# A change to a kernel

A Trainium2 kernel in Tile. Each change is traced through the code before it is run; then its result is given, and at the end why.

## The inputs

From the reference program:

~~~python
D_MODEL = 1024
BATCH = 1
SEQ = 256
DEPTH = 2
DEC_BATCH = 8
DEC_SEQ = 16
PAST_LEN = 128
CHUNK = 64
N_EVEN = (DEPTH + 1) // 2
N_ODD = DEPTH // 2
SC_WIDTH = D_MODEL // 2
SC_CONV = 3
FOX_HEADS = 8
HEAD_DIM = 64
FOX_WIDTH = FOX_HEADS * HEAD_DIM
Q_BLOCK = 128
EVEN_IN = 3 * SC_WIDTH + 3 * FOX_WIDTH + FOX_HEADS
FORGET_BIAS_INIT = 3.0
D_INNER = 2 * D_MODEL
SSM_HEAD_DIM = 64
SSM_HEADS = D_INNER // SSM_HEAD_DIM
SSM_GROUPS = 4
D_STATE = 128
SSM_CONV = 4
CONV_DIM = D_INNER + 2 * SSM_GROUPS * D_STATE
ODD_IN = D_INNER + CONV_DIM + SSM_HEADS
D_FF = 2816
FFN_CONV = 3
EPS = 1e-6
RESID_SCALE = (2 * DEPTH) ** -0.5
kernel_name = 'hybrid_stream_shortconv_fox_ssd_convffn'
~~~

The reference program's inputs, by name, type and shape:

~~~text
x_prompt: float32 [1, 256, 1024]
x_sample: float32 [8, 16, 1024]
cache_fox_k: float32 [1, 8, 128, 8, 64]
cache_fox_v: float32 [1, 8, 128, 8, 64]
cache_fox_logf: float32 [1, 8, 128, 8]
state_sconv: float32 [1, 8, 2, 512]
state_ssm_conv: float32 [1, 8, 3, 3072]
state_ssm: float32 [1, 8, 32, 64, 128]
state_ffn_conv: float32 [2, 8, 2, 2816]
norm_mix: float32 [2, 1024]
norm_ffn: float32 [2, 1024]
w_in_even: float32 [1, 1024, 3080]
conv_a_w: float32 [1, 3, 512]
q_norm: float32 [1, 64]
k_norm: float32 [1, 64]
b_forget: float32 [1, 8]
w_out_even: float32 [1, 1024, 1024]
w_in_odd: float32 [1, 1024, 5152]
ssm_conv_w: float32 [1, 4, 3072]
ssm_conv_b: float32 [1, 3072]
dt_bias: float32 [1, 32]
a_log: float32 [1, 32]
d_skip: float32 [1, 32]
ssm_norm: float32 [1, 2048]
w_out_odd: float32 [1, 2048, 1024]
w_up: float32 [2, 1024, 5632]
ffn_conv_w: float32 [2, 3, 2816]
ffn_conv_b: float32 [2, 2816]
w_down: float32 [2, 2816, 1024]
~~~

## The kernel

This version passes the check below. Parts that the changes do not touch are left out, as marked.

~~~python
from contextlib import ExitStack
import numpy as np
import concourse.bacc as bacc
import concourse.bass as bass
import concourse.tile as tile
from concourse import mybir
from concourse.bass_utils import run_bass_kernel_spmd
F32 = mybir.dt.float32
F32R = mybir.dt.float32r
I32 = mybir.dt.int32
AF = mybir.ActivationFunctionType
ALU = mybir.AluOpType
AX = mybir.AxisListType
PSUM = bass.MemoryType.PSUM
P = 128
NT = 384
KT = 8
NB, LB = 8, 16
NF = 22
# ... lines 20 to 26 stand in the diff
for _n, _w in _COLS:
# ... lines 28 to 34 stand in the diff
    NCST += _w
def _constants():
    c = np.zeros((P, NCST), np.float32)
    i = np.arange(P)
    k, q = i[:, None], i[None, :]
    same = (k // LB) == (q // LB)
    def put(name, a):
        o, w = CCOL[name]
        c[: a.shape[0], o:o + w] = a
    put("ident", np.eye(P))
    put("T", k <= q)
    put("Ts", (k <= q) & same)
    put("U", k > q)
    put("Us", (k > q) & same)
    put("Tj", (i % LB)[:, None] <= np.arange(LB)[None, :])
# ... lines 50 to 57 stand in the diff
    return np.asarray(v).reshape(-1, P).T
def _pack(x):
    x = {k: np.asarray(v) for k, v in x.items()}
    a = {}
    tok = np.concatenate([x["x_prompt"][0], x["x_sample"].reshape(NB * LB, -1)], 0)
    a["x"] = tok.T.reshape(KT, P, NT)
    blocks = []
    def fm(w, cols, kts=None):
        n = w.shape[0] // P
        for c in cols:
            for kt in (range(n) if kts is None else kts):
                blocks.append(w[kt * P:(kt + 1) * P, c:c + P])
    def tm(w, c):
        for kt in range(w.shape[0] // P):
            blocks.append(w[kt * P:(kt + 1) * P, c:c + 512])
# ... lines 73 to 99 left out
    w = np.concatenate(blocks, 1)
    a["w"] = w.reshape(P, -1, RC).transpose(1, 0, 2)
    def small(w):
        return w.reshape(KT, P, -1).transpose(1, 0, 2).reshape(P, -1)
    a["wsm"] = np.concatenate([small(x["w_in_even"][0][:, 3072:]), small(x["w_in_odd"][0][:, 5120:])], 1)
    prm = np.zeros((P, NPRM), np.float32)
    def put(name, arr, off=0):
        o = COL[name] + off
        prm[:, o:o + arr.shape[1]] = arr
    for l in range(2):
        put("g_mix", _cols(x["norm_mix"][l]), 8 * l)
        put("g_ffn", _cols(x["norm_ffn"][l]), 8 * l)
        for t in range(3):
            put("cvf", _cols(x["ffn_conv_w"][l, t]), (3 * l + t) * NF)
        put("cvfb", _cols(x["ffn_conv_b"][l]), l * NF)
    for t in range(3):
        put("cva", _cols(x["conv_a_w"][0, t]), 4 * t)
    for t in range(4):
        put("cvs", _cols(x["ssm_conv_w"][0, t]), 24 * t)
    put("cvsb", _cols(x["ssm_conv_b"][0]))
    put("qg", np.tile(x["q_norm"][0], 2)[:, None])
    def row(v):
        return np.broadcast_to(np.asarray(v)[None, :], (P, len(v)))
    put("bf", row(x["b_forget"][0]))
    put("dtb", row(x["dt_bias"][0]))
    put("alog", row(x["a_log"][0]))
    put("dsk", row(x["d_skip"][0]))
    a["prm"] = prm
    a["cst"] = _constants()
    a["krow"] = row(np.tile(x["k_norm"][0], 8))
# ... lines 130 to 135 left out
    a["st_ffn"] = np.stack([state(x["state_ffn_conv"][l], NF) for l in range(2)])
    ck = x["cache_fox_k"][0].reshape(NB, P, 4, P)
    a["kc"] = ck.transpose(0, 3, 2, 1)
    a["vc"] = x["cache_fox_v"][0].reshape(NB, P, 512)
    a["lfc"] = x["cache_fox_logf"][0].transpose(2, 0, 1)
    a["h0"] = x["state_ssm"][0].reshape(NB, 4, 512, P).transpose(0, 1, 3, 2)
    return {k: np.ascontiguousarray(v) for k, v in a.items()}
_OUT = {
    "o_y": (KT, P, NT), "o_k": (3, P, 512), "o_v": (3, P, 512), "o_lf": (P, 3, 8),
    "o_sc": (P, 4, 18), "o_sm": (P, 24, 27), "o_ff": (2, P, NF, 18),
    "o_hp": (4, P, 512), "o_hs": (NB, 4, P, 512),
}
def _unpack(r):
    tok = r["o_y"].reshape(1024, NT).T
    y_p, y_s = tok[:256].reshape(1, 256, 1024), tok[256:].reshape(NB, LB, 1024)
    def split(t, n):
        t = t.reshape(NT, 8, n)
        return t[:256].reshape(1, 1, 256, 8, n), t[256:].reshape(1, NB, LB, 8, n)
# ... lines 154 to 157 left out
    def conv(t, w):
        f = t.transpose(1, 0, 2).reshape(-1, 9 * w)
        return f[:, :w].T[None], f[:, w:].reshape(-1, NB, w).transpose(1, 2, 0)
    psc, ssc = conv(r["o_sc"], 2)
    psm, ssm = conv(r["o_sm"], 3)
    pf, sf = zip(*[conv(r["o_ff"][l], 2) for l in range(2)])
    hp = r["o_hp"].transpose(0, 2, 1).reshape(1, 1, 32, 64, P)
    hs = r["o_hs"].transpose(0, 1, 3, 2).reshape(1, NB, 32, 64, P)
    out = (y_p, y_s, pk, pv, plf, psc[None], psm[None], hp, np.stack(pf),
           sk, sv, slf, ssc[None], ssm[None], hs, np.stack(sf))
    return tuple(np.ascontiguousarray(o) for o in out)
def build(nc, tc, d, stop=None):
# ... lines 170 to 176 stand in the diff
    aux = ctx.enter_context(tc.tile_pool(name="aux", bufs=4, space=PSUM))
    def pmm(name):
        return mm.tile([P, 512], F32, tag="mm", name=name)
    def paux(name):
        return aux.tile([P, 512], F32, tag="aux", name=name)
    X = cp.tile([P, KT, NT], F32, name="X")
    prm = cp.tile([P, NPRM], F32, name="prm")
    cst = cp.tile([P, NCST], F32, name="cst")
    nc.sync.dma_start(out=prm, in_=d["prm"])
    for kt in range(KT):
        nc.sync.dma_start(out=X[:, kt, :], in_=d["x"][kt])
    nc.scalar.dma_start(out=cst, in_=d["cst"])
    def C(name, n=P):
        o, w = CCOL[name]
        return cst[:n, o:o + w]
    def prc(name, i):
        o = COL[name] + i
        return prm[:, o:o + 1]
    def prr(name, n):
        return prm[:, COL[name]:COL[name] + n]
    ident = C("ident")
    identR = cp.tile([P, P], F32R, name="identR")
    V.tensor_copy(identR, ident)
    causR = cp.tile([P, P], F32R, name="causR")
# ... lines 201 to 206 stand in the diff
    acc = cp.tile([P, NT], F32, name="acc")
    def f32(ap):
        return ap.bitcast(F32)
    def tt(out, a, b, op, eng=None):
        (eng or V).tensor_tensor(out=out, in0=a, in1=b, op=op)
    def stt(out, a, s, b, op0, op1):
        V.scalar_tensor_tensor(out=out, in0=a, scalar=s, in1=b, op0=op0, op1=op1)
    def act(out, a, f, **kw):
        S.activation(out, a, f, **kw)
    def rsqrt(out, x, n, tag):
        yi = tiny.tile([P, n], I32, tag=tag + "i", name=tag + "i")
        V.tensor_scalar(out=yi, in0=x.bitcast(I32), scalar1=1, scalar2=None, op0=ALU.logical_shift_right)
        ym = tiny.tile([P, n], I32, tag=tag + "m", name=tag + "m")
        V.tensor_scalar(out=ym, in0=yi, scalar1=-1.0, scalar2=float(0x5F3759DF), op0=ALU.mult, op1=ALU.add)
        y = f32(ym[:, :])
        for i in range(3):
            a = tiny.tile([P, n], F32, tag=tag + "a", name=tag + "a")
            tt(a, y, y, ALU.mult)
            b = tiny.tile([P, n], F32, tag=tag + "b", name=tag + "b")
            stt(b, a, -0.5, x, ALU.mult, ALU.mult)
            o = out if i == 2 else tiny.tile([P, n], F32, tag=tag + "o", name=tag + "o")
            stt(o, b, 1.5, y, ALU.add, ALU.mult)
            y = o
    def log1pexp(x, n):
        def t(tag, bufs=1):
            return tiny.tile([P, n], F32, tag="l" + tag, name="l" + tag, bufs=bufs)
# ... lines 233 to 237 left out
        V.tensor_scalar_add(den, u, 2.0)
        rz = t("r")
        V.reciprocal(rz, den)
# ... lines 241 to 245 left out
        V.tensor_scalar_mul(p, z2, 1.0 / 17.0)
        for c in (15.0, 13.0, 11.0, 9.0, 7.0, 5.0, 3.0):
            p2 = t("p", 2)
            stt(p2, p, 1.0 / c, z2, ALU.add, ALU.mult)
            p = p2
        w = t("u")
        stt(w, p, 1.0, z, ALU.add, ALU.mult)
        return w
    class Weights:
        def __init__(self):
            self.tiles, self.made, self.raw, self.pos = {}, 0, None, 0
            self.total = d["w"].shape[0] * (RC // WC)
        def make(self):
# ... lines 259 to 262 left out
            h = t % (RC // WC)
            if h == 0:
                self.raw = wraw.tile([P, RC], F32, tag="raw", name="raw")
                nc.sync.dma_start(out=self.raw, in_=d["w"][t // (RC // WC)])
            src = self.raw[:, h * WC:(h + 1) * WC]
# ... lines 268 to 282 left out
        T.matmul(out, lhsT=ah, rhs=bh, start=start, stop=False)
        T.matmul(out, lhsT=ah, rhs=bl, start=False, stop=False)
        T.matmul(out, lhsT=al, rhs=bh, start=False, stop=stop)
    def fm_group(ps, mh, ml, kts, start=True, stop=True):
        kts = list(kts)
        for i, kt in enumerate(kts):
            wh, wl = W.take()
            three(ps[:, :NT], wh, wl, mh[:, kt, :], ml[:, kt, :],
                  start and i == 0, stop and i == len(kts) - 1)
    def tm_group(name):
        ps = [pmm(f"{name}{b}") for b in range(3)]
        for kt in range(KT):
            wh, wl = W.take(512)
            for b in range(3):
                o = slice(b * P, (b + 1) * P)
                three(ps[b], Hh[:, kt, o], Hl[:, kt, o], wh, wl, kt == 0, kt == KT - 1)
        return ps
    wsm = wraw.tile([P, RC], F32, tag="raw", name="wsm")[:, 0:320]
    nc.scalar.dma_start(out=wsm, in_=d["wsm"])
    wsh = cp.tile([P, 320], F32R, name="wsh")
    wsl = cp.tile([P, 320], F32R, name="wsl")
    act(wsh, wsm, AF.Copy)
    tt(wsl, wsm, f32(wsh[:, :]), ALU.subtract)
    def small_group(off, n, name, pool):
        ps = paux(name)
        for kt in range(KT):
            c = slice(off + kt * n, off + (kt + 1) * n)
            three(ps[:n, :NT], wsh[:, c], wsl[:, c], Hh[:, kt, :], Hl[:, kt, :], kt == 0, kt == KT - 1)
        t = pool.tile([P, NT], F32, tag="sq", name=name + "s", bufs=2)
        act(t[:n, :], ps[:n, :NT], AF.Copy)
        ps = paux(name + "t")
        for b in range(3):
            T.transpose(ps[:, b * n:(b + 1) * n], t[:n, b * P:(b + 1) * P], ident[:n, :n])
        return ps
    def norm_tile(kt, gain, layer, pool):
        g = prc(gain, 8 * layer + kt)
        act(Hh[:, kt, :], X[:, kt, :], AF.Copy, scale=g)
        stt(Hl[:, kt, :], X[:, kt, :], g, f32(Hh[:, kt, :]), ALU.mult, ALU.subtract)
        if kt == 0:
            act(acc, X[:, kt, :], AF.Square)
        else:
            sq = pool.tile([P, NT], F32, tag="sq", name="sq", bufs=2)
            act(sq, X[:, kt, :], AF.Square)
            tt(acc, acc, sq, ALU.add)
    def norm_factor(pool, square=False):
        ps = paux("ss")
        for b in range(3):
            T.matmul(ps[:, b:b + 1], lhsT=acc[:, b * P:(b + 1) * P], rhs=C("ones")[:, 0:1], start=True, stop=True)
        v = tiny.tile([P, 3], F32, tag="v", name="v")
        V.tensor_scalar(out=v, in0=ps[:, 0:3], scalar1=1.0 / 1024, scalar2=EPS, op0=ALU.mult, op1=ALU.add)
        r = tiny.tile([P, 3], F32, tag="r", name="r")
        rsqrt(r[:, :], v[:, :], 3, "rq")
        D = pool.tile([P, NT], F32, tag="sq", name="D", bufs=2)
        for b in range(3):
            V.tensor_scalar_mul(D[:, b * P:(b + 1) * P], ident, r[:, b:b + 1])
        ps2 = paux("Rp")
        T.matmul(ps2[:, :NT], lhsT=C("ones")[:, :P], rhs=D, start=True, stop=True)
        act(R, ps2[:, :NT], AF.Copy)
        return r
    def residual(mt, ps):
        tt(X[:, mt, :], X[:, mt, :], ps[:, :NT], ALU.add)
    def tok_s(ap):
        return ap.rearrange("p (b t) -> p b t", t=LB)
    def padded(t, w):
        return t[:, 0:w + 256], t[:, w + 256:w + 256 + NB * (LB + w)].rearrange("p (b t) -> p b t", t=LB + w)
    def finish():
        ctx.close()
# ... lines 350 to 365 stand in the diff
    lfA = e1.tile([8, NB, 144], F32, name="lfA")
    nc.scalar.dma_start(out=lfA[:, :, 0:P], in_=d["lfc"])
    krow = e1.tile([P, 512], F32, name="krow")
    nc.scalar.dma_start(out=krow, in_=d["krow"])
    for kt in range(KT):
        norm_tile(kt, "g_mix", 0, e1)
    r = norm_factor(e1)
    R2 = e0.tile([P, NT], F32, name="R2")
    act(R2, R, AF.Square)
    r2 = tiny.tile([P, 3], F32, tag="r2", name="r2")
    tt(r2, r, r, ALU.mult)
    def heads(ap):
        return ap.rearrange("p (h e) -> p h e", e=64)
    def qk(name):
        ps = tm_group(name)
        raw = e1.tile([P, 3, 512], F32, tag="qk", name=name + "raw", bufs=2)
        ms = tiny.tile([P, 24], F32, tag="ms", name="ms")
        for b in range(3):
            sq = e1.tile([P, 512], F32, tag="hsq", name="hsq", bufs=2)
            act(sq, ps[b], AF.Square)
            V.tensor_copy(raw[:, b, :], ps[b])
            V.reduce_sum(out=ms[:, 8 * b:8 * b + 8], in_=heads(sq[:, :]), axis=AX.X)
        m3 = ms.rearrange("p (b h) -> p b h", h=8)
        t = tiny.tile([P, 24], F32, tag="ms2", name="ms2")
        t3 = t.rearrange("p (b h) -> p b h", h=8)
        tt(t3, m3, r2.unsqueeze(2).broadcast_to([P, 3, 8]), ALU.mult)
        v = tiny.tile([P, 24], F32, tag="ms3", name="ms3")
        V.tensor_scalar(out=v, in0=t, scalar1=1.0 / 64, scalar2=EPS, op0=ALU.mult, op1=ALU.add)
        s = tiny.tile([P, 24], F32, tag="hs", name="hs")
        rsqrt(s[:, :], v[:, :], 24, "hq")
        s2 = tiny.tile([P, 24], F32, tag="hs2", name="hs2")
        tt(s2.rearrange("p (b h) -> p b h", h=8), s.rearrange("p (b h) -> p b h", h=8),
           r.unsqueeze(2).broadcast_to([P, 3, 8]), ALU.mult)
        for b in range(3):
            tt(heads(raw[:, b, :]), heads(raw[:, b, :]),
               s2[:, 8 * b:8 * b + 8].unsqueeze(2).broadcast_to([P, 8, 64]), ALU.mult)
        return raw
    def to_features(src, name):
        ps = paux(name)
        for i in range(4):
            T.transpose(ps[:, i * P:(i + 1) * P], src[:, i * P:(i + 1) * P], ident)
        return ps.rearrange("p (k t) -> p k t", t=P)
    ps = small_group(0, 8, "f", e1)
    fx = tiny.tile([P, 24], F32, tag="fx", name="fx")
    for b in range(3):
        stt(fx[:, 8 * b:8 * b + 8], ps[:, 8 * b:8 * b + 8], r[:, b:b + 1], prr("bf", 8), ALU.mult, ALU.add)
    w = log1pexp(fx, 24)
    mn = tiny.tile([P, 24], F32, tag="mn", name="mn")
    V.tensor_scalar_min(mn, fx, 0.0)
    lf = e1.tile([P, 24], F32, name="lf")
    stt(lf, w, -2.0, mn, ALU.mult, ALU.add)
    nc.gpsimd.dma_start(out=d["o_lf"].rearrange("p b h -> p (b h)"), in_=lf)
    ps = paux("lfT")
    for b in range(3):
        T.transpose(ps[0:8, b * P:(b + 1) * P], lf[:, 8 * b:8 * b + 8], ident)
    lfP = e1.tile([8, 256], F32, name="lfP")
# ... lines 422 to 430 stand in the diff
    for b in range(3):
        ps = to_features(q[:, b, :], "qT")
        if b < 2:
            act(QT[:, :, b * P:(b + 1) * P], ps, AF.Copy, scale=qg8)
        else:
# ... lines 436 to 443 stand in the diff
        nc.gpsimd.dma_start(out=d["o_k"][b], in_=k[:, b, :])
        ps = to_features(k[:, b, :], "kT")
        act(KTt[:, :, b * P:(b + 1) * P], ps, AF.Copy)
    ps = tm_group("v")
    for b in range(3):
        act(vt[:, b, :], ps[b], AF.Copy, scale=r[:, b:b + 1])
        nc.gpsimd.dma_start(out=d["o_v"][b], in_=vt[:, b, :])
# ... lines 451 to 457 stand in the diff
        V.reduce_max(out=nm, in_=ps3, axis=AX.X, negate=True)
        for i in range(n):
            act(out3[:, i, :], ps3[:, i, :], AF.Exp, bias=nm[:, i:i + 1], accum_out=sums[i])
# ... lines 461 to 534 stand in the diff
    pnT = e2.tile([P, P], F32, name="pnT", bufs=1)
    V.tensor_copy(pnT, ps[:, 0:P])
# ... lines 537 to 563 stand in the diff
        fm_group(pu, Hh, Hl, range(KT))
        fm_group(pb, Hh, Hl, range(KT))
        u = e2.tile([P, NT], F32, tag="cu", name="cu")
        tt(u, pu[:, :NT], R2, ALU.mult)
        pad = e2.tile([P, 402], F32, tag="cpad", name="cpad")
        pp_, ps_ = padded(pad, 2)
        G.memset(pp_[:, 0:2], 0.0)
        G.tensor_copy(ps_[:, :, 0:2], stsc[:, i])
        tt(pp_[:, 2:], pg[:, 0:256], u[:, 0:256], ALU.mult)
        tt(ps_[:, :, 2:], tok_s(pg[:, 256:384]), tok_s(u[:, 256:384]), ALU.mult)
        G.tensor_copy(osc[:, i, 0:2], pp_[:, 256:258])
        G.tensor_copy(osc[:, i, 2:18].rearrange("p (b t) -> p b t", t=2), ps_[:, :, 16:18])
        c = e2.tile([P, 402], F32, tag="cc", name="cc")
        act(c[:, 0:400], pad[:, 0:400], AF.Copy, scale=prc("cva", i))
        for t in (1, 2):
            stt(c[:, 0:400], pad[:, t:400 + t], prc("cva", 4 * t + i), c[:, 0:400], ALU.mult, ALU.add)
        gr = e2.tile([P, NT], F32, tag="cg", name="cg")
        tt(gr, pb[:, :NT], R, ALU.mult)
        a = e2.tile([P, NT], F32, tag="sq", name="ca")
        tt(a[:, 0:256], gr[:, 0:256], c[:, 0:256], ALU.mult)
        tt(tok_s(a[:, 256:384]), tok_s(gr[:, 256:384]),
           c[:, 258:402].rearrange("p (b t) -> p b t", t=18)[:, :, 0:16], ALU.mult)
        act(yh[:, i, :], a, AF.Copy)
        tt(yl[:, i, :], a, f32(yh[:, i, :]), ALU.subtract)
    nc.gpsimd.dma_start(out=d["o_sc"], in_=osc)
    def out_proj(nkt, first, after):
        for m0 in (0, 4):
            ps = [pmm("op") for _ in range(4)]
            for m in range(4):
                fm_group(ps[m], yh, yl, range(0, first), True, False)
            for m in range(4):
                fm_group(ps[m], yh, yl, range(first, nkt), False, True)
                residual(m0 + m, ps[m])
                after(m0 + m)
    out_proj(8, 4, lambda mt: norm_tile(mt, "g_ffn", 0, e2))
    r = norm_factor(e2)
# ... lines 600 to 603 left out
    def ffn(layer, after, end):
        fs = ExitStack()
        fp = fs.enter_context(tc.tile_pool(name=f"f{layer}", bufs=2))
        hh = fp.tile([P, NF, NT], F32R, name="hh", bufs=1)
        hl = fp.tile([P, NF, NT], F32R, name="hl", bufs=1)
        st = fp.tile([P, NF, NB, 2], F32, name="st", bufs=1)
        so = fp.tile([P, NF, 18], F32, name="so", bufs=1)
        nc.gpsimd.dma_start(out=st, in_=d["st_ffn"][layer])
        for j in range(NF):
            pa, pg = pmm("fa"), pmm("fg")
            fm_group(pa, Hh, Hl, range(KT))
# ... lines 615 to 617 left out
            G.memset(pp_[:, 0:2], 0.0)
            G.tensor_copy(ps_[:, :, 0:2], st[:, j])
            tt(pp_[:, 2:], pa[:, 0:256], R[:, 0:256], ALU.mult)
            tt(ps_[:, :, 2:], tok_s(pa[:, 256:384]), tok_s(R[:, 256:384]), ALU.mult)
            G.tensor_copy(so[:, j, 0:2], pp_[:, 256:258])
            G.tensor_copy(so[:, j, 2:18].rearrange("p (b t) -> p b t", t=2), ps_[:, :, 16:18])
            c = fp.tile([P, 402], F32, tag="c", name="c")
            act(c[:, 0:400], pad[:, 0:400], AF.Identity, scale=prc("cvf", 3 * layer * NF + j),
                bias=prc("cvfb", layer * NF + j))
            for t in (1, 2):
                stt(c[:, 0:400], pad[:, t:400 + t], prc("cvf", (3 * layer + t) * NF + j), c[:, 0:400],
                    ALU.mult, ALU.add)
            s = fp.tile([P, 402], F32, tag="s", name="s")
            act(s[:, 0:400], c[:, 0:400], AF.Silu)
            gr = fp.tile([P, NT], F32, tag="gr", name="gr")
            tt(gr, pg[:, :NT], R, ALU.mult)
            hd = fp.tile([P, NT], F32, tag="hd", name="hd")
            tt(hd[:, 0:256], gr[:, 0:256], s[:, 0:256], ALU.mult)
            tt(tok_s(hd[:, 256:384]), tok_s(gr[:, 256:384]),
               s[:, 258:402].rearrange("p (b t) -> p b t", t=18)[:, :, 0:16], ALU.mult)
            act(hh[:, j, :], hd, AF.Copy)
            tt(hl[:, j, :], hd, f32(hh[:, j, :]), ALU.subtract)
# ... lines 640 to 648 left out
    r = ffn(0, lambda mt, p: norm_tile(mt, "g_mix", 1, p), norm_factor)
    if stop == "ffn0":
        return finish()
    od = ExitStack()
    o0 = od.enter_context(tc.tile_pool(name="o0", bufs=1))
    o1 = od.enter_context(tc.tile_pool(name="o1", bufs=2))
    sts = o0.tile([P, 24, NB, 3], F32, name="sts")
    osm = o0.tile([P, 24, 27], F32, name="osm")
    nc.gpsimd.dma_start(out=sts, in_=d["st_ssm"])
    dt = o0.tile([P, 96], F32, name="dt")
    dA = o0.tile([P, 96], F32, name="dA")
# ... lines 660 to 665 stand in the diff
        ps = pmm("xbc")
        fm_group(ps, Hh, Hl, range(KT))
        pad = o1.tile([P, 411], F32, tag="pad", name="pad4")
        pp_, ps_ = padded(pad, 3)
        G.memset(pp_[:, 0:3], 0.0)
        G.tensor_copy(ps_[:, :, 0:3], sts[:, i])
        tt(pp_[:, 3:], ps[:, 0:256], R[:, 0:256], ALU.mult)
        tt(ps_[:, :, 3:], tok_s(ps[:, 256:384]), tok_s(R[:, 256:384]), ALU.mult)
        G.tensor_copy(osm[:, i, 0:3], pp_[:, 256:259])
        G.tensor_copy(osm[:, i, 3:27].rearrange("p (b t) -> p b t", t=3), ps_[:, :, 16:19])
        c = o1.tile([P, 411], F32, tag="c", name="c4")
        act(c[:, 0:408], pad[:, 0:408], AF.Identity, scale=prc("cvs", i), bias=prc("cvsb", i))
        for t in (1, 2, 3):
            stt(c[:, 0:408], pad[:, t:408 + t], prc("cvs", 24 * t + i), c[:, 0:408], ALU.mult, ALU.add)
        act(out[:, 0:256], c[:, 0:256], AF.Silu)
        act(tok_s(out[:, 256:384]), c[:, 259:411].rearrange("p (b t) -> p b t", t=19)[:, :, 0:16], AF.Silu)
    ps = small_group(64, 32, "dt", o1)
    dx = tiny.tile([P, 96], F32, tag="dx", name="dx", bufs=1)
    for b in range(3):
        stt(dx[:, 32 * b:32 * b + 32], ps[:, 32 * b:32 * b + 32], r[:, b:b + 1], prr("dtb", 32), ALU.mult, ALU.add)
    w = log1pexp(dx, 96)
    mx = tiny.tile([P, 96], F32, tag="mxx", name="mxx", bufs=1)
    V.tensor_scalar_max(mx, dx, 0.0)
    stt(dt, w, 2.0, mx, ALU.mult, ALU.add)
    ea = tiny.tile([P, 32], F32, tag="ea", name="ea")
# ... lines 691 to 696 stand in the diff
    ps = paux("E")
    for b in range(3):
        a_ = dA[:, 32 * b:32 * b + 32]
        T.matmul(ps[:, 32 * b:32 * b + 32], lhsT=C("T" if b < 2 else "Ts"), rhs=a_, start=True, stop=True)
        T.matmul(ps[:, 96 + 32 * b:128 + 32 * b], lhsT=C("U" if b < 2 else "Us"), rhs=a_, start=True, stop=True)
    T.matmul(ps[:, 192:256], lhsT=C("ones")[:, :P], rhs=dA[:, 0:64], start=True, stop=True)
    T.matmul(ps[:, 256:512], lhsT=C("ones")[:, :P], rhs=dAm.rearrange("p b h -> p (b h)"), start=True, stop=True)
    act(E, ps, AF.Exp)
    tt(wdt, E[:, 96:192], dt, ALU.mult)
    tjd = t512("hn", 2, (P, 32, LB))
    tt(tjd, dA[:, 64:96].unsqueeze(2).broadcast_to([P, 32, LB]),
       C("Tj").unsqueeze(1).broadcast_to([P, 32, LB]), ALU.mult)
    ps = paux("sgS")
    T.matmul(ps, lhsT=C("Us"), rhs=tjd.rearrange("p h j -> p (h j)"), start=True, stop=True)
    act(decS, ps, AF.Exp)
    def channels(g):
        Bg, Cg = t512("B", 2, (P, NT)), t512("C", 2, (P, NT))
        conv4(16 + g, Bg)
        conv4(20 + g, Cg)
        ps = paux("cb")
        for b in range(3):
            o = slice(b * P, (b + 1) * P)
            T.matmul(ps[:, o], lhsT=Bg[:, o], rhs=Cg[:, o], start=True, stop=True)
        CB = t512("CB", 2, (P, 3, P))
        for b in range(3):
            tt(CB[:, b, :], ps[:, b * P:(b + 1) * P], C("T" if b < 2 else "Ts"), ALU.mult)
# ... lines 723 to 731 stand in the diff
            ps = paux("xT")
# ... lines 733 to 742 stand in the diff
        ys, S0 = [], None
        for b in range(3):
            o = slice(b * P, (b + 1) * P)
# ... lines 746 to 765 stand in the diff
                dsv = decS[:, 128 * g:128 * g + 128].rearrange("p (h j) -> p h j", j=LB)
                tt(mix.rearrange("p h (b j) -> p h b j", j=LB),
                   tok_s(CB[:, 2, :]).unsqueeze(1).broadcast_to([P, 8, NB, LB]),
                   dsv.unsqueeze(2).broadcast_to([P, 8, NB, LB]), ALU.mult)
            py = paux("y")
            for h in range(8):
                T.matmul(py[:, 64 * h:64 * h + 64], lhsT=mix[:, h, :], rhs=xdt[:, 64 * h:64 * h + 64],
                         start=True, stop=True)
            tt(y, y, py, ALU.add)
            if b == 1:
# ... lines 776 to 805 stand in the diff
                ph = paux("S")
                T.matmul(ph, lhsT=Bt[:, b, :], rhs=xw, start=True, stop=True)
                if b == 0:
                    S0 = t512("S0", 1)
                    act(S0, ph, AF.Copy)
                else:
                    S1 = t512("hn")
                    tt(heads(S1[:, :]), heads(S0[:, :]), bc64(E[:, 224 + 8 * g:232 + 8 * g]), ALU.mult)
                    tt(S1, S1, ph, ALU.add)
                    nc.gpsimd.dma_start(out=d["o_hp"][g], in_=S1)
            ys.append(y)
        return ys
    def project_z():
        ps = tm_group("z")
        zs = t512("zs", 1, (P, 3, 512))
        for b in range(3):
            act(zs[:, b, :], ps[b], AF.Silu, scale=r[:, b:b + 1])
        return zs
    def gate(g, ys, zs):
        ssq = tiny.tile([P, 3], F32, tag="ssq", name="ssq")
        for b in range(3):
            tt(ys[b], ys[b], zs[:, b, :], ALU.mult)
            act(t512("xdt"), ys[b], AF.Square, accum_out=ssq[:, b:b + 1])
        v = tiny.tile([P, 3], F32, tag="v", name="v")
        V.tensor_scalar(out=v, in0=ssq, scalar1=1.0 / 512, scalar2=EPS, op0=ALU.mult, op1=ALU.add)
        rg = tiny.tile([P, 3], F32, tag="rg", name="rg")
        rsqrt(rg[:, :], v[:, :], 3, "rq")
        snr = t512("snr", 1)
        nc.gpsimd.dma_start(out=snr, in_=d["snrow"][:, 512 * g:512 * g + 512])
        yh = o1.tile([P, 4, NT], F32R, tag="yh", name="yh2", bufs=1)
        yl = o1.tile([P, 4, NT], F32R, tag="yl", name="yl2", bufs=1)
        for b in range(3):
            stt(ys[b], ys[b], rg[:, b:b + 1], snr, ALU.mult, ALU.mult)
            ps = to_features(ys[b], "yT")
            o = slice(b * P, (b + 1) * P)
            act(yh[:, :, o], ps, AF.Copy)
            tt(yl[:, :, o], ps, f32(yh[:, :, o]), ALU.subtract)
        return yh, yl
    def add_out(yh, yl, last):
        for mt in range(KT):
            ps = pmm("op")
            fm_group(ps, yh, yl, range(4))
            residual(mt, ps)
            if last:
                norm_tile(mt, "g_ffn", 1, o1)
    cur, out = channels(0), None
    for g in range(4):
        ys = scan(g, *cur)
# ... lines 854 to 861 left out
    r = norm_factor(o1)
# ... lines 863 to 880 left out
~~~

## The check

Each version is built for the chip and then run in the instruction-level simulator with its race detector on. The run must end, and the outputs must be finite and agree with the reference within bounds. A version can fail by a data race, a semaphore race, a deadlock, NaN or inf, wrong values, a read of memory that it has not written, or a refusal by the build. The simulator fills memory that was never written with NaN and refuses most reads of bytes that still belong to an earlier tile. Tile gives a tile its slot at its first write; tiles of one tag take their slots in the order in which the code first writes them, while other ready work may be reordered; a deadlock over slots is found when the kernel is built. The race detector takes semaphore waits and drains, with what follows from them, as order. Queue order serves between TensorE's matmuls and transposes, except in the row-tile case below; on another engine it does not order a compute instruction's write after an earlier compute instruction's read, whatever the distance. It also counts as data races, when nothing orders them, two engines on one PSUM bank and 32-partition quadrant, reads included; two matmuls from different row tiles of one tiling mode into one bank and quadrant; and two Pool instructions in which different Q7 cores both read or both write the same 16 partitions, the cores being counted from each operand's start partition. A wait on an engine's compute instruction covers its earlier compute instructions. Most reads of SBUF or PSUM bytes last written under another tensor's name are refused, padding included.

## Change 1, to the kernel above

~~~diff
--- before.py
+++ after.py
@@ -20,7 +20,7 @@
 EPS = 1e-6
 NEG = -1.0e30
 WC = 1024
-RC = 2048
+RC = 1024
 _COLS = [("g_mix", 16), ("g_ffn", 16), ("cva", 12), ("cvf", 132), ("cvfb", 44),
          ("cvs", 96), ("cvsb", 24), ("qg", 1), ("bf", 8), ("dtb", 32), ("alog", 32), ("dsk", 32)]
 COL, NPRM = {}, 0
@@ -28,7 +28,7 @@
     COL[_n] = NPRM
     NPRM += _w
 _CST = [("ident", 128), ("T", 128), ("Ts", 128), ("U", 128), ("Us", 128), ("Tj", 16),
-        ("caus", 128), ("smask", 16), ("bmask", 8), ("nid8", 8), ("nidS", 128), ("ones", 256)]
+        ("caus", 128), ("smask", 16), ("bmask", 8), ("bmask4", 4), ("nid8", 8), ("nidS", 128), ("ones", 256)]
 CCOL, NCST = {}, 0
 for _n, _w in _CST:
     CCOL[_n] = (NCST, _w)
@@ -50,8 +50,12 @@
     put("caus", np.where(q > k, NEG, 0.0))
     put("smask", np.where(np.arange(LB)[None, :] > (i % LB)[:, None], NEG, 0.0))
     put("bmask", (i // LB)[:, None] == np.arange(NB)[None, :])
-    put("nid8", -np.eye(8))
-    put("nidS", np.where(np.arange(8)[:, None] == q // LB, -1.0, 0.0))
+    put("bmask4", ((i % 64) // LB)[:, None] == np.arange(4)[None, :])
+    j8 = np.arange(8)
+    h64 = np.full((64, 1), -1)
+    h64[0:8, 0], h64[32:40, 0] = j8, j8
+    put("nid8", np.where(h64 == j8[None, :], -1.0, 0.0))
+    put("nidS", np.where(h64 == q // LB, -1.0, 0.0))
     put("ones", np.ones((P, 256)))
     return c
 def _cols(v):
@@ -170,7 +174,7 @@
     ctx = ExitStack()
     V, S, G, T = nc.vector, nc.scalar, nc.gpsimd, nc.tensor
     cp = ctx.enter_context(tc.tile_pool(name="cp", bufs=1))
-    wraw = ctx.enter_context(tc.tile_pool(name="wraw", bufs=2))
+    wraw = ctx.enter_context(tc.tile_pool(name="wraw", bufs=3))
     wsp = ctx.enter_context(tc.tile_pool(name="wsp", bufs=3))
     tiny = ctx.enter_context(tc.tile_pool(name="tiny", bufs=2))
     mm = ctx.enter_context(tc.tile_pool(name="mm", bufs=4, space=PSUM))
@@ -201,6 +205,12 @@
     V.tensor_copy(causR, C("caus"))
     smaskR = cp.tile([P, LB], F32R, name="smaskR")
     V.tensor_copy(smaskR, C("smask"))
+    nid8R = cp.tile([64, 8], F32R, name="nid8R")
+    V.tensor_copy(nid8R, C("nid8", 64))
+    nidSR = cp.tile([64, P], F32R, name="nidSR")
+    V.tensor_copy(nidSR, C("nidS", 64))
+    UR = cp.tile([P, P], F32R, name="UR")
+    V.tensor_copy(UR, C("U"))
     Hh = cp.tile([P, KT, NT], F32R, name="Hh")
     Hl = cp.tile([P, KT, NT], F32R, name="Hl")
     R = cp.tile([P, NT], F32, name="R")
@@ -350,16 +360,18 @@
     ev = ExitStack()
     e0 = ev.enter_context(tc.tile_pool(name="e0", bufs=1))
     QT = e0.tile([P, 4, 256], F32, name="QT")
-    Qb = e0.tile([P, 4, NB, P], F32, name="Qb")
+    Qb = e0.tile([P, 4, NB, 32], F32, name="Qb")
     KTt = e0.tile([P, 4, NT], F32, name="KTt")
     vt = e0.tile([P, 3, 512], F32, name="vt")
     yh = e0.tile([P, KT, NT], F32R, name="yh")
     yl = e0.tile([P, KT, NT], F32R, name="yl")
-    cumP = e0.tile([8, 256], F32, name="cumP")
-    cumS = e0.tile([8, NB, 144], F32, name="cumS")
+    cumP = e0.tile([64, 256], F32R, name="cumP")
+    cumS = e0.tile([64, NB * 144], F32R, name="cumS")
+    V.memset(f32(cumP[:, :]), 0.0)
+    V.memset(f32(cumS[:, :]), 0.0)
     stsc = e0.tile([P, 4, NB, 2], F32, name="stsc")
     osc = e0.tile([P, 4, 18], F32, name="osc")
-    G.memset(Qb.rearrange("p k b c -> p (k b c)"), 0.0)
+    V.memset(Qb.rearrange("p k b c -> p (k b c)"), 0.0)
     nc.scalar.dma_start(out=stsc, in_=d["st_sc"])
     e1s = ExitStack()
     e1 = e1s.enter_context(tc.tile_pool(name="e1", bufs=1))
@@ -422,9 +434,14 @@
     V.tensor_copy(lfP, ps[0:8, 0:256])
     V.tensor_copy(lfA[:, :, P:P + LB], ps[0:8, 256:384].rearrange("p (b t) -> p b t", t=LB))
     on8 = C("ones", 8)
-    V.tensor_tensor_scan(cumP, on8, lfP, 0.0, ALU.mult, ALU.add)
+    cum = e1.tile([8, 256 + NB * 144], F32, name="cum")
+    V.tensor_tensor_scan(cum[:, 0:256], on8, lfP, 0.0, ALU.mult, ALU.add)
     for b in range(NB):
-        V.tensor_tensor_scan(cumS[:, b, :], on8[:, 0:144], lfA[:, b, :], 0.0, ALU.mult, ALU.add)
+        o = 256 + 144 * b
+        V.tensor_tensor_scan(cum[:, o:o + 144], on8[:, 0:144], lfA[:, b, :], 0.0, ALU.mult, ALU.add)
+    for dst, c in ((cumP, cum[:, 0:256]), (cumS, cum[:, 256:])):
+        act(dst[0:8, :], c, AF.Copy)
+        tt(dst[32:40, :], c, f32(dst[0:8, :]), ALU.subtract)
     qg8 = tiny.tile([P, 1], F32, tag="qg8", name="qg8")
     V.tensor_scalar_mul(qg8, prc("qg", 0), 0.125)
     q = qk("q")
@@ -436,8 +453,7 @@
             for kt in range(4):
                 for half in range(2):
                     rows = slice(64 * half, 64 * half + 64)
-                    h = 2 * kt + half
-                    V.tensor_scalar_mul(Qb[rows, kt, :, 16 * h:16 * h + 16], tok_s(ps[rows, kt, :]), qg8[rows, :])
+                    V.tensor_scalar_mul(Qb[rows, kt, :, 16 * half:16 * half + 16], tok_s(ps[rows, kt, :]), qg8[rows, :])
     k = qk("k")
     for b in range(3):
         tt(k[:, b, :], k[:, b, :], krow, ALU.mult, G)
@@ -451,7 +467,6 @@
     e1s.close()
     e2s = ExitStack()
     e2 = e2s.enter_context(tc.tile_pool(name="e2", bufs=2))
-    nid8 = C("nid8", 8)
     def softmax(ps3, out3, sums):
         n = len(sums)
         nm = tiny.tile([P, n], F32, tag="mx", name="mx")
@@ -461,74 +476,78 @@
     for qb in range(2):
         nk = P * (qb + 1)
         nh = 512 // nk
-        po = paux("po")
-        sums = tiny.tile([P, 8], F32, tag="sums", name="sums")
+        po = paux("po").rearrange("p (k t) -> p k t", t=P)
         for h0 in range(0, 8, 2 * nh):
             banks = [paux("s").rearrange("p (h k) -> p h k", k=nk) for _ in range(2)]
+            for par in range(2):
+                for i in range(nh):
+                    h = h0 + 2 * i + par
+                    T.matmul(banks[par][:, i, :], lhsT=nid8R[:, h:h + 1].broadcast_to([64, P]), rhs=cumP[:, 0:nk],
+                             start=i == 0, stop=False)
+                    T.matmul(banks[par][:, i, nk - P:nk], lhsT=identR, rhs=causR, start=False, stop=False)
             for i in range(nh):
-                for par in range(2):
-                    h = h0 + 2 * i + par
-                    s3 = banks[par]
-                    T.matmul(s3[:, i, :], lhsT=nid8[:, h:h + 1].broadcast_to([8, P]), rhs=cumP[:, 0:nk],
-                             start=i == 0, stop=False)
-                    T.matmul(s3[:, i, nk - P:nk], lhsT=identR, rhs=causR, start=False, stop=False)
                 for par in range(2):
                     kt = (h0 + 2 * i) // 2
                     rows = slice(64 * par, 64 * par + 64)
                     T.matmul(banks[par][:, i, :], lhsT=QT[rows, kt, qb * P:(qb + 1) * P], rhs=KTt[rows, kt, 0:nk],
                              start=False, stop=i == nh - 1)
+            pts = []
             for par in range(2):
                 pr = e2.tile([P, nh, nk], F32, tag="pr", name="pr")
-                softmax(banks[par], pr, [sums[:, h0 + 2 * i + par:h0 + 2 * i + par + 1] for i in range(nh)])
+                sm = tiny.tile([P, nh], F32, tag="sm", name="sm")
+                softmax(banks[par], pr, [sm[:, i:i + 1] for i in range(nh)])
+                rs = tiny.tile([P, nh], F32, tag="rs", name="rs")
+                V.reciprocal(rs, sm)
+                tt(pr, pr, rs.unsqueeze(2).broadcast_to([P, nh, nk]), ALU.mult)
                 pt = paux("pt")
                 for i in range(nh):
                     for kb in range(qb + 1):
                         o = (i * (qb + 1) + kb) * P
                         T.transpose(pt[:, o:o + P], pr[:, i, kb * P:(kb + 1) * P], ident)
-                pts = e2.tile([P, 512], F32, tag="pts", name="pts")
-                V.tensor_copy(pts, pt)
-                for i in range(nh):
-                    h = h0 + 2 * i + par
-                    for kb in range(qb + 1):
-                        o = (i * (qb + 1) + kb) * P
-                        first = h0 == 0 and par == 0 and i == 0 and kb == 0
-                        T.matmul(po[:, 64 * h:64 * h + 64], lhsT=pts[:, o:o + P], rhs=vt[:, kb, 64 * h:64 * h + 64],
-                                 start=first, stop=h == 7 and kb == qb)
-        rs = tiny.tile([P, 8], F32, tag="rs", name="rs")
-        V.reciprocal(rs, sums)
-        ao = e2.tile([P, 512], F32, tag="ao", name="ao", bufs=1)
-        tt(heads(ao[:, :]), heads(po[:, :]), rs.unsqueeze(2).broadcast_to([P, 8, 64]), ALU.mult)
-        ps = to_features(ao, "aoT")
+                ptt = e2.tile([P, 512], F32, tag="pts", name="pts", bufs=3)
+                V.tensor_copy(ptt, pt)
+                pts.append(ptt)
+            for i in range(nh):
+                kt = h0 // 2 + i
+                for kb in range(qb + 1):
+                    o = (i * (qb + 1) + kb) * P
+                    for par in range(2):
+                        h = 2 * kt + par
+                        T.matmul(po[64 * par:64 * par + 64, kt, :], lhsT=vt[:, kb, 64 * h:64 * h + 64],
+                                 rhs=pts[par][:, o:o + P], start=kt == 0 and kb == 0, stop=kt == 3 and kb == qb)
         o = slice(qb * P, (qb + 1) * P)
-        act(yh[:, 4:8, o], ps, AF.Copy)
-        tt(yl[:, 4:8, o], ps, f32(yh[:, 4:8, o]), ALU.subtract)
+        act(yh[:, 4:8, o], po, AF.Copy)
+        tt(yl[:, 4:8, o], po, f32(yh[:, 4:8, o]), ALU.subtract)
     pn = e2.tile([P, NB, LB], F32, name="pn", bufs=1)
     pTp = e2.tile([P, NB, P], F32, name="pTp", bufs=1)
+    rS = e2.tile([P, NB], F32, name="rS", bufs=1)
     for b0 in range(0, NB, 3):
         nb = min(3, NB - b0)
         ps = paux("ss")
         s3 = ps[:, :nb * 144].rearrange("p (b k) -> p b k", k=144)
+        T.matmul(ps[:, :nb * 144], lhsT=nidSR, rhs=cumS[:, 144 * b0:144 * (b0 + nb)], start=True, stop=False)
+        for i in range(nb):
+            T.matmul(s3[:, i, P:144], lhsT=identR, rhs=smaskR, start=False, stop=False)
         for i in range(nb):
             b = b0 + i
             kc = e2.tile([P, 4, P], F32, tag="kvc", name="kc", bufs=3)
             nc.sync.dma_start(out=kc, in_=d["kc"][b])
-            T.matmul(s3[:, i, :], lhsT=C("nidS", 8), rhs=cumS[:, b, :], start=i == 0, stop=False)
-            T.matmul(s3[:, i, P:144], lhsT=identR, rhs=smaskR, start=False, stop=False)
-            for kt in range(4):
-                T.matmul(s3[:, i, 0:P], lhsT=Qb[:, kt, b, :], rhs=kc[:, kt, :], start=False, stop=False)
-                T.matmul(s3[:, i, P:144], lhsT=Qb[:, kt, b, :], rhs=KTt[:, kt, 256 + LB * b:256 + LB * (b + 1)],
-                         start=False, stop=i == nb - 1 and kt == 3)
+            for new in range(2):
+                for kt in range(4):
+                    rows = slice(32 * kt, 32 * kt + 32)
+                    if new:
+                        T.matmul(s3[rows, i, P:144], lhsT=Qb[:, kt, b, :], rhs=KTt[:, kt, 256 + LB * b:256 + LB * (b + 1)],
+                                 start=False, stop=i == nb - 1)
+                    else:
+                        T.matmul(s3[rows, i, 0:P], lhsT=Qb[:, kt, b, :], rhs=kc[:, kt, :], start=False, stop=False)
         pr = e2.tile([P, nb, 144], F32, tag="prs", name="prs")
         sm = tiny.tile([P, nb], F32, tag="sms", name="sms")
         softmax(s3, pr, [sm[:, i:i + 1] for i in range(nb)])
-        rs = tiny.tile([P, nb], F32, tag="rss", name="rss")
-        V.reciprocal(rs, sm)
-        pp = e2.tile([P, nb, P], F32, tag="pp", name="pp")
-        tt(pp, pr[:, :, 0:P], rs.unsqueeze(2).broadcast_to([P, nb, P]), ALU.mult)
-        tt(pn[:, b0:b0 + nb, :], pr[:, :, P:144], rs.unsqueeze(2).broadcast_to([P, nb, LB]), ALU.mult)
+        V.reciprocal(rS[:, b0:b0 + nb], sm)
+        V.tensor_copy(pn[:, b0:b0 + nb, :], pr[:, :, P:144])
         pt = paux("pt")
         for i in range(nb):
-            T.transpose(pt[:, i * P:(i + 1) * P], pp[:, i, :], ident)
+            T.transpose(pt[:, i * P:(i + 1) * P], pr[:, i, 0:P], ident)
         V.tensor_copy(pTp[:, b0:b0 + nb, :], pt[:, :nb * P].rearrange("p (b k) -> p b k", k=P))
     ps = paux("pn")
     T.transpose(ps[:, 0:P], pn.rearrange("p b t -> p (b t)"), ident)
@@ -537,27 +556,30 @@
     pTm = e2.tile([P, NB, P], F32, name="pTm", bufs=1)
     for b in range(NB):
         V.tensor_scalar_mul(pTm[:, b, :], pnT, C("bmask")[:, b:b + 1])
-    pa = [paux("pa") for _ in range(2)]
-    for kt in range(4):
-        o = (kt % 2) * 256
-        T.matmul(pa[kt // 2][:, o:o + 256], lhsT=vt[:, 2, kt * P:(kt + 1) * P], rhs=pTm[:, :, 32 * kt:32 * kt + 32],
-                 start=kt % 2 == 0, stop=False)
-    for b in range(NB):
-        vc = e2.tile([P, 512], F32, tag="kvc", name="vc", bufs=3)
-        nc.sync.dma_start(out=vc, in_=d["vc"][b])
-        for kt in range(4):
-            o = (kt % 2) * 256 + 32 * b
-            T.matmul(pa[kt // 2][:, o:o + 32], lhsT=vc[:, kt * P:(kt + 1) * P], rhs=pTp[:, b, 32 * kt:32 * kt + 32],
-                     start=False, stop=b == NB - 1 and kt % 2 == 1)
     for j in range(2):
+        pa = paux("pa")
+        for i in range(4):
+            b = 4 * j + i
+            vc = e2.tile([P, 512], F32, tag="kvc", name="vc", bufs=3)
+            nc.sync.dma_start(out=vc, in_=d["vc"][b])
+            for new in range(2):
+                for kt in range(4):
+                    lhs = (pTm if new else pTp)[:, b, 32 * kt:32 * kt + 32]
+                    rhs = (vt[:, 2, :] if new else vc)[:, kt * P:(kt + 1) * P]
+                    T.matmul(pa[32 * kt:32 * kt + 32, i * P:(i + 1) * P], lhsT=lhs, rhs=rhs,
+                             start=i == 0 and not new, stop=i == 3 and new == 1)
+        ao = e2.tile([P, 4, P], F32, tag="ao", name="ao", bufs=1)
+        tt(ao, pa.rearrange("p (b c) -> p b c", c=P), rS[:, 4 * j:4 * j + 4].unsqueeze(2).broadcast_to([P, 4, P]), ALU.mult)
+        ps = paux("aoT")
+        for i in range(4):
+            T.transpose(ps[:, i * P:(i + 1) * P], ao[:, i, :], ident)
         for half in range(2):
             rows = slice(64 * half, 64 * half + 64)
-            src = pa[j].rearrange("p (k b c) -> p k b c", k=2, c=32)[rows, :, :, 16 * half:16 * half + 16]
-            for kk in range(2):
-                kt = 4 + 2 * j + kk
-                oh = tok_s(yh[rows, kt, 256:384])
-                act(oh, src[:, kk], AF.Copy)
-                tt(tok_s(yl[rows, kt, 256:384]), src[:, kk], f32(oh), ALU.subtract)
+            src = ps.rearrange("p (b k c) -> p k b c", b=4, c=32)[rows, :, :, 16 * half:16 * half + 16]
+            o = slice(256 + 64 * j, 320 + 64 * j)
+            oh = yh[rows, 4:8, o].rearrange("p k (b t) -> p k b t", t=LB)
+            act(oh, src, AF.Copy)
+            tt(yl[rows, 4:8, o].rearrange("p k (b t) -> p k b t", t=LB), src, f32(oh), ALU.subtract)
     for i in range(4):
         pg, pu, pb = pmm("gc"), pmm("gu"), pmm("gb")
         fm_group(pg, Hh, Hl, range(KT))
@@ -660,6 +682,9 @@
     E = o0.tile([P, 512], F32, name="E")
     wdt = o0.tile([P, 96], F32, name="wdt")
     decS = o0.tile([P, 512], F32, name="decS")
+    Cms = [o0.tile([P, NB, 32], F32, name=f"Cm{i}") for i in range(2)]
+    for t in Cms:
+        V.memset(t.rearrange("p b c -> p (b c)"), 0.0)
     def t512(tag, bufs=2, shape=(P, 512)):
         return o1.tile(list(shape), F32, tag=tag, name=tag + "_", bufs=bufs)
     def conv4(i, out):
@@ -691,6 +716,10 @@
     act(ea, prr("alog", 32), AF.Exp)
     stt(dA.rearrange("p (b h) -> p b h", h=32), dt.rearrange("p (b h) -> p b h", h=32), -1.0,
         ea.unsqueeze(1).broadcast_to([P, 3, 32]), ALU.mult, ALU.mult)
+    dAh = o0.tile([P, 64], F32R, name="dAh")
+    dAl = o0.tile([P, 64], F32R, name="dAl")
+    act(dAh, dA[:, 0:64], AF.Copy)
+    tt(dAl, dA[:, 0:64], f32(dAh[:, :]), ALU.subtract)
     dAm = t512("hn", 2, (P, NB, 32))
     tt(dAm, dA[:, 64:96].unsqueeze(1).broadcast_to([P, NB, 32]),
        C("bmask").unsqueeze(2).broadcast_to([P, NB, 32]), ALU.mult)
@@ -723,9 +752,27 @@
         ps = paux("bT")
         for b in range(3):
             T.transpose(ps[:, b * P:(b + 1) * P], Bg[:, b * P:(b + 1) * P], ident)
-        Bt = t512("Bt", 2, (P, 3, P))
-        act(Bt, ps[:, :NT].rearrange("p (b n) -> p b n", n=P), AF.Copy)
-        xt = t512("xt", 2, (P, 3, 512))
+        Bt = t512("Bt", 2, (P, 2, P))
+        act(Bt, ps[:, :256].rearrange("p (b n) -> p b n", n=P), AF.Copy)
+        pB = ps[:, 256:384]
+        Bd = t512("Bd", 1, (P, 2, P))
+        for side in range(2):
+            for half in range(2):
+                act(Bd[64 * half:64 * half + 64, side, :], pB[64 * side:64 * side + 64, :], AF.Copy)
+        Bh = o1.tile([P, NB, P], F32R, tag="Bh", name="Bh", bufs=1)
+        for bb in range(NB):
+            act(Bh[:, bb, :], Bd[:, bb // 4, :], AF.Copy, scale=C("bmask4")[:, bb % 4:bb % 4 + 1])
+        B2 = o1.tile([P, P], F32R, tag="B2", name="B2", bufs=1)
+        act(B2, pB, AF.Copy)
+        Bl2 = t512("Bl2", 1, (P, P))
+        tt(Bl2, pB, f32(B2[:, :]), ALU.subtract)
+        Bl = o1.tile([P, NB, P], F32R, tag="Bl", name="Bl", bufs=1)
+        tt(Bl, Bl2.unsqueeze(1).broadcast_to([P, NB, P]), C("bmask").unsqueeze(2).broadcast_to([P, NB, P]), ALU.mult, G)
+        Cm = Cms[g % 2]
+        c4 = Cg[:, 256:384].rearrange("p (j two t) -> p j two t", two=2, t=LB)
+        for two in range(2):
+            G.tensor_copy(Cm[:, two::2, 16 * two:16 * two + 16], c4[:, :, two, :])
+        xt = t512("xt", 1, (P, 3, 512))
         for i in range(4):
             xf = t512("xf", 2, (P, NT))
             conv4(4 * g + i, xf)
@@ -733,10 +780,10 @@
             for b in range(3):
                 T.transpose(ps[:, b * P:(b + 1) * P], xf[:, b * P:(b + 1) * P], ident)
             act(xt[:, :, i * P:(i + 1) * P], ps[:, :NT].rearrange("p (b n) -> p b n", n=P), AF.Copy)
-        return Cg, CB, Bt, xt
+        return Cg, Cm, CB, Bt, Bh, Bl, xt
     def bc64(ap):
         return ap.unsqueeze(2).broadcast_to([P, 8, 64])
-    def scan(g, Cg, CB, Bt, xt):
+    def scan(g, Cg, Cm, CB, Bt, Bh, Bl, xt):
         h8 = slice(8 * g, 8 * g + 8)
         def col(t, b, off=0):
             return t[:, off + 32 * b + 8 * g:off + 32 * b + 8 * g + 8]
@@ -746,20 +793,27 @@
             x3 = heads(xt[:, b, :])
             xdt = t512("xdt")
             tt(heads(xdt[:, :]), x3, bc64(col(dt, b)), ALU.mult)
-            xw = t512("xw")
+            xw = t512("xw", 1)
             tt(heads(xw[:, :]), x3, bc64(col(wdt, b)), ALU.mult)
+            if b == 2:
+                xs = o1.tile([P, 2, 512], F32R, tag="xs", name="xs", bufs=1)
+                for side in range(2):
+                    own, other = slice(64 * side, 64 * side + 64), slice(64 - 64 * side, 128 - 64 * side)
+                    act(xs[own, side, :], xw[own, :], AF.Copy)
+                    tt(xs[other, side, :], xw[own, :], f32(xs[own, side, :]), ALU.subtract)
             y = t512("y", 4)
             tt(heads(y[:, :]), x3, bc64(prr("dsk", 32)[:, h8]), ALU.mult)
             mix = t512("mix", 1, (P, 8, P))
             if b < 2:
                 for hf in range(2):
-                    td = t512("td", 3, (P, 4, P))
                     c0 = 32 * b + 8 * g + 4 * hf
-                    tt(td, C("T").unsqueeze(1).broadcast_to([P, 4, P]),
-                       dA[:, c0:c0 + 4].unsqueeze(2).broadcast_to([P, 4, P]), ALU.mult, G)
                     ps = paux("sg")
-                    T.matmul(ps, lhsT=C("U"), rhs=td.rearrange("p h q -> p (h q)"), start=True, stop=True)
-                    dec = t512("td", 3, (P, 4, P))
+                    for i, part in enumerate((dAh, dAl)):
+                        td = o1.tile([P, 4, P], F32R, tag="tdr", name="tdr", bufs=2)
+                        tt(td, C("T").unsqueeze(1).broadcast_to([P, 4, P]),
+                           f32(part[:, c0:c0 + 4]).unsqueeze(2).broadcast_to([P, 4, P]), ALU.mult, G)
+                        T.matmul(ps, lhsT=UR, rhs=td.rearrange("p h q -> p (h q)"), start=i == 0, stop=i == 1)
+                    dec = t512("td", 2, (P, 4, P))
                     act(dec.rearrange("p h q -> p (h q)"), ps, AF.Exp)
                     tt(mix[:, 4 * hf:4 * hf + 4, :], dec, CB[:, b, :].unsqueeze(1).broadcast_to([P, 4, P]), ALU.mult)
             else:
@@ -776,30 +830,22 @@
                 pi = paux("yi")
                 T.matmul(pi, lhsT=Cg[:, o], rhs=S0, start=True, stop=True)
             if b == 2:
-                pi_t = paux("yiT")
-                Bm = t512("Bm", 1, (P, NB, P))
-                for bb in range(NB):
-                    V.tensor_scalar_mul(Bm[:, bb, :], Bt[:, 2, :], C("bmask")[:, bb:bb + 1])
-                for bb in range(NB):
+                pi = paux("yi")
+                for bb in (0, 2, 4, 6, 1, 3, 5, 7):
                     h0 = t512("h0")
                     nc.sync.dma_start(out=h0, in_=d["h0"][bb, g])
-                    for i in range(4):
-                        T.matmul(pi_t[:, i * P + LB * bb:i * P + LB * (bb + 1)], lhsT=h0[:, i * P:(i + 1) * P],
-                                 rhs=Cg[:, 256 + LB * bb:256 + LB * (bb + 1)], start=True, stop=True)
+                    rows = slice(32 * (bb // 2), 32 * (bb // 2) + 32)
+                    T.matmul(pi[rows, :], lhsT=Cm[:, bb, :], rhs=h0, start=bb % 2 == 0, stop=bb % 2 == 1)
                     ph = paux("hn")
-                    T.matmul(ph, lhsT=Bm[:, bb, :], rhs=xw, start=True, stop=True)
+                    T.matmul(ph, lhsT=Bh[:, bb, :], rhs=xs[:, bb // 4, :], start=True, stop=False)
+                    T.matmul(ph, lhsT=Bl[:, bb, :], rhs=xs[:, bb // 4, :], start=False, stop=True)
                     hn = t512("hn")
                     tt(heads(hn[:, :]), heads(h0[:, :]), bc64(E[:, 256 + 32 * bb + 8 * g:264 + 32 * bb + 8 * g]),
                        ALU.mult, G)
                     tt(hn, hn, ph, ALU.add)
                     nc.gpsimd.dma_start(out=d["o_hs"][bb, g], in_=hn)
-                yiT = t512("yi")
-                act(yiT, pi_t, AF.Copy)
-                pi = paux("yi")
-                for i in range(4):
-                    T.transpose(pi[:, i * P:(i + 1) * P], yiT[:, i * P:(i + 1) * P], ident)
             if b:
-                yi = t512("yi")
+                yi = t512("yi", 1)
                 tt(heads(yi[:, :]), heads(pi[:, :]), bc64(col(E, b)), ALU.mult)
                 tt(y, y, yi, ALU.add)
             if b < 2:
~~~

### Trace

1. Hunks in order.
- `RC` 1024, `wraw` bufs 3: one weight tile per raw slot.
- Constants: `bmask4` new; `nid8`, `nidS` 64 rows, with -1 at rows h and 32+h.
- `nid8R`, `nidSR`, `UR`: F32R copies in `cp`.
- `Qb` last dim 32; `cumP`, `cumS` 64-partition F32R, memset; scans into `cum`, then a high/low split at partitions 0:8 and 32:40.
- Prompt attention: score matmuls reordered; `pr` normalised early; `po` feature-major in two column tiles; tags `sm`, `rs`, `pts` (3).
- Sample attention: 32-row column tiles; `rS`; `pa` per `j`; `ao`, `aoT`.
- Odd layer: `Cms`, `dAh`/`dAl`, `Bd`, `Bh`, `B2`, `Bl2`, `Bl`, `xs`, `tdr`; `xt`, `xw`, `yi` get one slot; `pi` held over the `bb` loop.

2. Weight stream. With `RC // WC` = 1, `h` = 0 each time and `src` = `raw[:, 0:1024]`, the full tile. `wsm` takes `[:, 0:320]` of 1024. The column order is unchanged. The body of `take` is left out.

3. `cum` split. Do the new VectorE operands start in one quadrant? `tt(dst[32:40, :], c, f32(dst[0:8, :]))` has both inputs at partition 0; only the output starts at 32. Rows 8:32 and 40:64 hold the memset zeros, so the K=64 read meets written bytes. `nid8R[:, h]` selects rows h and 32+h, giving -(high+low). `nidS`: query row q carries head q//16, and -1 matches no column index.

4. Prompt scores, PSUM bits. qb=0: nk=128, nh=4, one `h0` trip; qb=1: nk=256, nh=2, `h0` = 0, 4. Each bank gets `start=i == 0` once. The `nid8R` matmul of later `i` lands on clear bits and overwrites; `causR` and QK add.

5. Prompt scores, row tiles. The `nid8R` matmul grows from K=8 to K=64, so it becomes a 64-row tile at row 0, the mode of the QK matmuls. The Trainium skill, page "PSUM — Partial Sum Buffer", states that different row tiles must not access one bank at the same time and that software has to synchronise them. `banks[0]` takes `nid8R` and `QT[0:64]`, both row tile 0. `banks[1]` takes `nid8R` at partitions 0:64 and later `lhsT=QT[rows, ...]` with `rows` = 64:128. Both outputs have 128 partitions, so all four quadrants of that bank are shared.
TensorE order for qb=0: bank 0 four pairs (`nid8R`, `causR`); bank 1 four pairs; then QK par 0 into bank 0, QK par 1 into bank 1. Is anything but queue order between `nid8R` for i=3 and the par 1 QK for i=0? One full-array `causR` matmul and one QK into bank 0 stand between. Tile gives two TensorE instructions only queue order. The QK matmuls may wait on ScalarE for `QT` and `KTt`, but those copies precede the attention and follow no `nid8R` matmul, so the waits carry no completion of it. The passing code had a K=8 operand there, a 32-row mode that differs from the QK mode. The change brings row tiles 0 and 64 of one mode into one bank and quadrant: a data race under the check's rule, on every schedule, unless the full-array matmul between them is counted as order. No printed line or rule grants that.

6. Slots in the prompt loop. `aux` has 4: `po`, two banks, `pt`. `pt` for par 0 is freed by `tensor_copy(ptt, pt)`, which needs only a `pts` slot, and two of three are live per trip. qb=1, `h0`=4: the banks reuse slots freed by `softmax` or by `tensor_copy(ptt, pt)`. The third and fourth `ptt` follow PV matmuls of the earlier trip, which need nothing later. No cycle forms.

7. `po` bits. `start=kt == 0 and kb == 0` fires once per par; par 0 clears quadrants 0-1, par 1 quadrants 2-3. For kt=1..3, kb=0 overwrites on clear bits and kb=1 adds. `lhsT` = `vt[:, kb, 64h:64h+64]` (K=128 keys, M=64) gives features by queries, head 2kt+par at partitions 64·par, the layout `yh[:, 4:8, o]` had. These are column tiles on disjoint partitions.

8. Sample scores. The `nidSR` matmul has N = 432, 432, 288 and `start=True`; it sets bits on all quadrants. It is K=64, M=128; the rest in that bank are K=128, so no second 64-row tile appears. `Qb[:, kt, b, :]` holds head 2kt in columns 0:16 on rows 0:64 and head 2kt+1 in 16:32 on rows 64:128, zero elsewhere. Output row 32kt+16·half+t equals 16h+t, matching `smask` and `nidS`.

9. Sample PV. For i=0, `new`=0, four starts clear one quadrant each; i=1..3 overwrite, `new`=1 adds. `rS` is filled for b0 = 0, 3, 6 before `ao`. After the transpose, partitions are value features of pair kt, `rows` picks the half, and columns 256+64j cover batches 4j..4j+3. The index map holds.

10. State update. `Bd[:, side]` repeats tokens 64·side.. on both halves; `bmask4` keeps batch bb%4 in each. `xs[:, side]` carries the high part on `own` and the low part on `other`, so `Bh`·`xs` = Bh·xh + Bh·xl. `Bl` is masked to batch bb's own rows, where `xs` is high. The `xs` subtraction reads two inputs from the same start partition. The `Bd` copies shift 64 partitions on ScalarE; the Trainium skill does not say whether that is allowed.

11. `pi` for b=2. Order 0,2,4,6 starts quadrants 0..3; 1,3,5,7 add. `Cm[:, bb]` places its 16 tokens at columns 16·(bb%2), other columns zero from the memset. `channels(g+1)` writes the other `Cms` buffer. The two Pool copies both span 128 partitions from 0, so each core keeps its own 16.

12. One-slot tags. `xt`, `Bd`, `Bh`, `B2`, `Bl` of `channels(g+1)` need the readers in `scan(g)` finished. The printed loop calls `scan(g, *cur)` first; the lines after it are left out. `xw` for b+1 follows the matmul or `xs` split of b. `tdr`: i=0 starts, i=1 adds, two slots. `o1` gains `Bh`, `Bl`, `xs` (4 KiB each) and loses an `xt` slot (6 KiB) and `Bm`; `wraw` shrinks from 16 to 12 KiB.

13. Weighing. Values, accumulation bits and slots close. The remaining build risks are the F32R operand forms and the shifted copies. The finding of step 5 is structural and arises in the first prompt block, before any odd-layer code: K=64 at row 0 against K=64 at row 64 in `banks[1]`. The forecast is a data race on that PSUM bank, with a pass possible if the intervening `causR` matmul counts as order.

Verdict before the run: it fails with a data race (chance of passing: 30 in 100).

### Result

The version failed with a data race.

~~~text
PsumBankConflict: PSUM bank conflict (core 0): PE WRITE(s_756) and the earlier PE WRITE(s_756) both use PSUM bank 4, partitions 0-31, and nothing orders them: the earlier instruction is PE instruction #289 and engine PE is only synchronized with PE instructions through #235. PSUM collision: two Tensor Engine matmuls from different row tiles (stationary operands at SBUF partitions 0 and 64, tiling mode 64x128) write the same PSUM bank quadrant (partitions 0-127 and 0-127) without ordering. The PE array runs different row tiles of one tiling mode concurrently; on trn2 this is NRT error 1004 (PSUM_COLLISION) at 4 or more fp32 columns per matmul and silently wrong sums at 1-2 columns.
Prior Instruction I-771 :  PE Matmult out=[dt.float32@s_756_set+384:[[512, 128], [1, 128]]] in=[dt.float32r@cumP_117_set:[[256, 64], [1, 128]], dt.float32r@nid8R_92_set+7:[[8, 64], [0, 128]]] start_tensor_calc=False stop_tensor_calc=False tile_size=(64, 128) tile_position=(0, 0) 
Current Instruction I-774 :  PE Matmult out=[dt.float32@s_756_set:[[512, 128], [1, 128]]] in=[dt.float32@KTt_113_set+98304:[[1536, 64], [1, 128]], dt.float32@QT_111_set+65536:[[1024, 64], [1, 128]]] start_tensor_calc=False stop_tensor_calc=False tile_size=(64, 128) tile_position=(64, 0) 
~~~

## Trying a fix

Step 5 found it: I-771 is the `nid8R` matmul of `i` = 3 (64x128, row 0), I-774 the odd-head QK of `i` = 0 (row 64), both in `banks[1]`, bank 4. The `nid8R` operand needs all 128 rows, zeros in 64:128, leaving no second 64-row tile.

~~~diff
--- before.py
+++ after.py
@@ -206,6 +206,6 @@
     smaskR = cp.tile([P, LB], F32R, name="smaskR")
     V.tensor_copy(smaskR, C("smask"))
-    nid8R = cp.tile([64, 8], F32R, name="nid8R")
-    V.tensor_copy(nid8R, C("nid8", 64))
+    nid8R = cp.tile([P, 8], F32R, name="nid8R")
+    V.tensor_copy(nid8R, C("nid8"))
     nidSR = cp.tile([64, P], F32R, name="nidSR")
     V.tensor_copy(nidSR, C("nidS", 64))
@@ -366,5 +366,5 @@
     yh = e0.tile([P, KT, NT], F32R, name="yh")
     yl = e0.tile([P, KT, NT], F32R, name="yl")
-    cumP = e0.tile([64, 256], F32R, name="cumP")
+    cumP = e0.tile([P, 256], F32R, name="cumP")
     cumS = e0.tile([64, NB * 144], F32R, name="cumS")
     V.memset(f32(cumP[:, :]), 0.0)
@@ -483,5 +483,5 @@
                 for i in range(nh):
                     h = h0 + 2 * i + par
-                    T.matmul(banks[par][:, i, :], lhsT=nid8R[:, h:h + 1].broadcast_to([64, P]), rhs=cumP[:, 0:nk],
+                    T.matmul(banks[par][:, i, :], lhsT=nid8R[:, h:h + 1].broadcast_to([P, P]), rhs=cumP[:, 0:nk],
                              start=i == 0, stop=False)
                     T.matmul(banks[par][:, i, nk - P:nk], lhsT=identR, rhs=causR, start=False, stop=False)
~~~

The bias matmul becomes a full-array one like `causR`, so each bank holds only one 64-row tile position. `np.zeros` in `_constants` and the whole-tile memset of `cumP` fill rows 64:128, so the sums stay the same. Tiles reserve all 128 partitions anyway, so no space is added. The sample banks pair `nidSR` only with K=128 matmuls. What remains is a later race or wrong value that the first stop hid, in code not yet simulated. Chance of passing: 82 in 100.

The patched version passed the check.

The run confirms that the full-array `nid8R` matmul removes the race and that nothing later fails; the patched version was not run on a chip. The patch cures the fault: no second 64-row tile is left in `banks[1]`. It keeps the whole change and gives up only the 64-row size of the `nid8R` matmul. The word "needs" in the cause is too strong, since a semaphore-borne order would also do.

## Why change 1 failed

The rule that decides the case is in the message and agrees with the Trainium skill, page "PSUM — Partial Sum Buffer": different row tiles of one tiling mode must not write one bank and quadrant at once, whatever the columns. Before the change the K=8 operand likely lay outside the mode of the QK matmuls, so `banks[1]` held a single row tile of that mode.

On a chip such an overlap gives error 1004 at 128 columns; whether the intervening `causR` matmul prevents the overlap there is not run.

The trace in hindsight. Step 5 decided it. A detail of step 12 is false: it places the readers of `Bd` and `B2` in `scan(g)`, but they are read only in `channels`, by the writes of `Bh` and `Bl2`; the forecast does not rest on it. The result settles the doubt of steps 5 and 13: the `causR` matmul between is not counted as order. The patched version retains the shifted `Bd` copies, the F32R operands, the K=64 `nidSR` matmul and the one-slot tags, so steps 8, 10 and 12 close for the simulator. Steps 2 and 12 rested on left-out lines; the 32-row mode of K=8 in step 5 was inferred. No second fault was named, and none showed.

To carry over. When a change alters a matmul's K or the partition at which its operands start, list every matmul into the same PSUM bank with its tiling mode and operand start partition; two from different row tiles of one tiling mode that write the same 32-partition quadrant need a wait or an explicit drain between them, separate banks or quadrants, one row tile for both or another tiling mode for one of them, as in the repair, where one was made full-array. A full-array matmul issued between them does not count as order in the check.
